# A change to a kernel

A Trainium2 kernel in Tile for eight cores. Each change is traced through the code before it is run; then its result is given, and at the end why.

## The inputs

From the reference program:

~~~python
D_MODEL = 1024
BATCH = 1
SEQ = 1024
DEPTH = 1
CHUNK = 64
Q_BLOCK = 128
PLE_DIM = 256
GDN_HEADS = 4
GDN_DK = 128
GDN_DV = 128
GDN_CONV = 4
MLA_HEADS = 4
MLA_NOPE = 128
MLA_ROPE = 64
MLA_V = 128
MLA_Q_LORA = 384
MLA_KV_LORA = 256
ROPE_THETA = 10000.0
D_FF = 2816
FFN_CONV = 3
ALPHA = (2.0 * DEPTH) ** 0.25
BETA = (8.0 * DEPTH) ** -0.25
NORM_EPS = 1e-6
GDN_QK = GDN_HEADS * GDN_DK
GDN_VW = GDN_HEADS * GDN_DV
D_IN = 2 * GDN_QK + 2 * GDN_VW + 2 * GDN_HEADS + MLA_Q_LORA + MLA_KV_LORA + MLA_ROPE
D_MIX = GDN_VW + MLA_HEADS * MLA_V
kernel_name = "hybrid_gdn_mla_convffn_deepnorm"
_drawn_inputs = setup_float32
def setup_float32(seed: int = 0) -> dict:
    key = jax.random.key(0)
    ks = jax.random.split(key, 24)
    f32 = jnp.float32
    L = DEPTH
    def nrm(k, shape, scale):
        return jax.random.normal(k, shape, f32) * scale
    dt = jnp.exp(jax.random.uniform(ks[5], (L, GDN_HEADS), f32, math.log(1e-3), math.log(1e-1)))
    return {
        "x": nrm(ks[0], (BATCH, SEQ, D_MODEL), 1.0),
        "p": nrm(ks[1], (L, BATCH, SEQ, PLE_DIM), 1.0),
        "w_in": nrm(ks[2], (L, D_MODEL, D_IN), D_MODEL ** -0.5),
        "gdn_conv_w": nrm(ks[3], (L, GDN_CONV, 2 * GDN_QK + GDN_VW), GDN_CONV ** -0.5),
        "gdn_a_log": jnp.log(jax.random.uniform(ks[4], (L, GDN_HEADS), f32, 1.0, 16.0)),
        "gdn_dt_bias": dt + jnp.log(-jnp.expm1(-dt)),
        "gdn_norm_g": 1.0 + nrm(ks[6], (L, GDN_DV), 0.02),
        "mla_q_norm_g": 1.0 + nrm(ks[7], (L, MLA_Q_LORA), 0.02),
        "mla_w_q_up": nrm(ks[8], (L, MLA_Q_LORA, MLA_HEADS * (MLA_NOPE + MLA_ROPE)), MLA_Q_LORA ** -0.5),
        "mla_kv_norm_g": 1.0 + nrm(ks[9], (L, MLA_KV_LORA), 0.02),
        "mla_w_kv_up": nrm(ks[10], (L, MLA_KV_LORA, MLA_HEADS * (MLA_NOPE + MLA_V)), MLA_KV_LORA ** -0.5),
        "w_out": nrm(ks[11], (L, D_MIX, D_MODEL), BETA * D_MIX ** -0.5),
        "ln1_g": 1.0 + nrm(ks[12], (L, D_MODEL), 0.02),
        "ln1_b": nrm(ks[13], (L, D_MODEL), 0.02),
        "ffn_w_up": nrm(ks[14], (L, D_MODEL, 2 * D_FF), D_MODEL ** -0.5),
        "ffn_conv_w": nrm(ks[15], (L, FFN_CONV, 2 * D_FF), FFN_CONV ** -0.5),
        "ffn_conv_b": nrm(ks[16], (L, 2 * D_FF), 0.01),
        "ffn_w_down": nrm(ks[17], (L, D_FF, D_MODEL), BETA * D_FF ** -0.5),
        "ple_w_gate": nrm(ks[18], (L, D_MODEL, D_MODEL), D_MODEL ** -0.5),
        "ple_b_gate": nrm(ks[19], (L, D_MODEL), 0.01),
        "ple_w_proj": nrm(ks[20], (L, PLE_DIM, D_MODEL), BETA * PLE_DIM ** -0.5),
        "ln2_g": 1.0 + nrm(ks[21], (L, D_MODEL), 0.02),
        "ln2_b": nrm(ks[22], (L, D_MODEL), 0.02),
    }
def setup_float32(seed=0):
    import zlib
    import numpy as np
    out = dict(_drawn_inputs(seed))
    spreads = {}
    factors = {'gdn_a_log': 2.87,
     'gdn_norm_g': 39.16,
     'mla_q_norm_g': 8.0,
     'mla_kv_norm_g': 8.0,
     'ln1_g': 2.844,
     'ln1_b': 2.722,
     'ffn_conv_b': 8.0,
     'ple_b_gate': 200.0,
     'ln2_g': 20.707,
     'ln2_b': 21.331}
    for name, (base, spread) in spreads.items():
        noise = np.random.default_rng([zlib.crc32(name.encode()), seed]).standard_normal(out[name].shape)
        drawn = base * np.exp(spread * noise) if base else spread * noise
        out[name] = __import__('jax').numpy.asarray(drawn.astype(out[name].dtype))
    for name, factor in factors.items():
        out[name] = (out[name] * factor).astype(out[name].dtype)
    return out
def setup_inputs():
    return {k: jnp.asarray(v).astype(jnp.bfloat16) for k, v in setup_float32(0).items()}
~~~

## The kernel

This version passes the check below. Parts that the changes do not touch are left out, as marked.

~~~python
import ml_dtypes
import numpy as np
import concourse.bass as bass
from concourse import mybir
from concourse.libnrt import PhysicalAddress, get_dma_mask_from_physical, logical_to_physical_core_id
F32 = mybir.dt.float32
BF = mybir.dt.bfloat16
ALU = mybir.AluOpType
ACT = mybir.ActivationFunctionType
AX = mybir.AxisListType
RG = [list(range(8))]
ALPHA = 2.0**0.25
EPS = 1e-6
BIG = 1e30
SC = 192.0**-0.5
DUMP = None
KB = 1024
def input_shard_spec():
    return {"p": (None, None, ("core_a", "core_b", "hbm"), None)}
def _bf(a):
    return np.ascontiguousarray(a).astype(ml_dtypes.bfloat16)
def _tables():
    i = np.arange(128)
    t, s = i[:, None], i[None, :]
    blk = lambda n: (t // n) == (s // n)
    mats = [np.eye(128)]
    mats.append((t <= s) * 1.0)
    mats.append(np.where(s >= t, 0.0, -BIG))
    mats.append((blk(8) & (s > t)) * 1.0)
    mats.append((blk(8) & (s < t)) * 1.0)
    for n in (8, 16, 32, 64):
        mats.append((blk(2 * n) & (t // n % 2 == 0) & (s // n % 2 == 1)) * -1.0)
    constb = _bf(np.concatenate(mats, 1))
    inv = 10000.0 ** (-np.arange(0, 64, 2, dtype=np.float64) / 64)
    ang = np.arange(1024)[:, None] * inv[None, :]
    cos, sin = np.cos(ang), np.sin(ang)
    ropet = np.concatenate([cos, sin], 1).astype(np.float32)
    ct = np.concatenate([cos, cos], 1).T.reshape(64, 8, 128).transpose(1, 0, 2)
    st = np.concatenate([-sin, sin], 1).T.reshape(64, 8, 128).transpose(1, 0, 2)
    ropef = np.stack([ct, st], 2).reshape(8 * 64, 2 * 128).astype(np.float32)
    key_chunk = np.arange(1024) // 64
    mk = np.zeros((8, 2, 1024))
    for c in range(8):
        for r in range(2):
            mk[c, r] = np.where(key_chunk <= 2 * c + r, 0.0, -BIG)
    ind = np.zeros((2, 4, 128))
    ind[0, :, :64] = 1
    ind[1, :, 64:] = 1
    sel = np.zeros((8, 128, 9))
    for c in range(8):
        if c > 0:
            sel[c, :, c - 1] = 1
            sel[c, :, 8] = 1
    return constb, ropet, ropef, _bf(mk.reshape(16, 1024)), _bf(ind), sel.reshape(8 * 128, 9).astype(np.float32)
def _lowest(mask, n):
    ids = [e for e in range(16) if mask >> e & 1][:n]
    assert len(ids) == n
    return sum(1 << e for e in ids)
class _Region:
    def __init__(self, pool, base, end):
        self.pool, self.at, self.end = pool, base, end
    def tile(self, shape, dtype, name, bufs=1):
        n = 4 if dtype == F32 else 2
        for d in shape[1:]:
            n *= d
        n = (n + 31) // 32 * 32
        off = self.at
        self.at += n * bufs
        assert self.at <= self.end, (name, self.at, self.end)
        return self.pool.tile(shape, dtype, name=name, offset=off, bufs=bufs), off
def kernel(tc, ins, outs):
    nc = tc.nc
    V, S, G, T = nc.vector, nc.scalar, nc.gpsimd, nc.tensor
    ins = {k: v[tuple(slice(None) for _ in v.shape)] for k, v in ins.items()}
    I = {k: v[0] for k, v in ins.items()}
    pid = nc.sync.partition_id()
    constb_h, ropet_h, ropef_h, mk_h, ind_h, sel_h = [nc.inline_tensor(a, name=f"tbl{i}") for i, a in enumerate(_tables())]
    sync_dep = mybir.DependencyInfo(mybir.DependencyClass.Sync, mybir.DependencyReason.DATA)
    def dump(name, ap):
        if DUMP is not None:
            DUMP(nc, name, ap)
    def mm(out, l, r, start, stop, **kw):
        return T.matmul(out, l, r, start=start, stop=stop, **kw)
    def bc(ap, axis, n):
        a = ap.unsqueeze(axis)
        sh = list(a.shape)
        sh[axis] = n
        return a.to_broadcast(sh)
    nosync = mybir.DependencyInfo(mybir.DependencyClass.NoSync, mybir.DependencyReason.DATA)
    def after(inst, prev):
        tc.add_manual_dep(inst.ins, prev.ins.name, nosync, reason="activation table order")
        return inst
    def last_send():
        return next(i.name for i in reversed(nc.cur_bb.bb.instructions) if type(i).__name__.startswith("InstRemoteDMABroadcast"))
    flat = lambda t: t[:].rearrange("p a b -> p (a b)")
    bulk = []
    def ld(dst, src, behind=None):
        i = nc.sync.dma_start(out=dst, in_=src)
        if behind is not None:
            tc.add_manual_dep(i.ins, behind, sync_dep, reason="leave the queue to the exchange")
        if len(bulk) >= 3:
            tc.add_manual_dep(i.ins, bulk[-3], sync_dep, reason="keep the queue short ahead of the exchanges")
        bulk.append(i.ins.name)
    with tc.sbuf_pool(name="sb", bufs=1) as pool, tc.psum_pool(name="psA", bufs=4) as psA, tc.psum_pool(
        name="psB", bufs=1
    ) as psB:
        def bankA():
            return psA.tile([128, 512], F32, name="bankA")
        def bankB():
            return psB.tile([128, 512], F32, name="bankB", bufs=4, offset=0)
        def tbankA():
            return psA.tile([128, 8, 128], BF, name="tbankA", tag="bankA")
        def tbankB():
            return psB.tile([128, 8, 128], BF, name="tbankB", tag="bankB", bufs=4, offset=0)
        oA, oB = 0, 13 * KB
        oC = oB + 32 * KB
        oD = oC + 16 * KB
        oE = oD + 44160
        top = 212800
        RA = _Region(pool, oA, oB)
        A = lambda shape, dt, name: RA.tile(shape, dt, name)[0]
        x_t = A([128, 1024], BF, "x_t")
        cb = A([128, 9, 128], BF, "cb")
        sel = A([128, 9], F32, "sel")
        colsE = A([128, 48], F32, "colsE")
        colsF = A([128, 22], F32, "colsF")
        colsL = A([128, 176], F32, "colsL")
        bgate = A([1, 1024], BF, "bgate")
        pp = A([128, 1024], BF, "pp")
        catT = A([128, 8, 128], BF, "catT")
        ones = A([128, 128], BF, "ones")
        eps_c = A([128, 1], F32, "eps_c")
        hl128 = A([128, 1], F32, "hl128")
        ident = cb[:, 0, :]
        Uinc = cb[:, 1, :]
        at = lambda shape, dt, name, off: pool.tile(shape, dt, name=name, offset=off)
        WUP = [128, 8, 2, 256]
        w_out = at([128, 8, 1024], BF, "w_out", oB)
        w_pg = at([128, 8, 1024], BF, "w_pg", oB + 16 * KB)
        wup, wdn = [None] * 11, [None] * 11
        for j in range(2):
            wup[j] = at(WUP, BF, f"wup{j}", oC + j * 8 * KB)
        w_k = at([128, 8, 512], BF, "w_k", oD)
        w_ab = at([128, 8, 704], BF, "w_ab", oD + 8192)
        w_v = at([128, 8, 512], BF, "w_v", oD + 19584)
        w_q = at([128, 8, 512], BF, "w_q", oD + 27776)
        w_z = at([128, 8, 512], BF, "w_z", oD + 35968)
        def load_wup(j, off=None, behind=None):
            if off is not None:
                wup[j] = at(WUP, BF, f"wup{j}", off)
            for g in range(2):
                c0 = g * 2816 + j * 256
                ld(wup[j][:, :, g, :], I["ffn_w_up"][:, c0 : c0 + 256].rearrange("(k p) n -> p k n", p=128), behind)
        def load_wdn(j):
            wdn[j] = at([128, 2, 1024], BF, f"wdn{j}", oE + (j + (j > 4)) * 4 * KB)
            ld(wdn[j][:], I["ffn_w_down"][j * 256 : (j + 1) * 256, :].rearrange("(k p) n -> p k n", p=128))
        eG1, eG2, eM, eC = oE, oE + 31 * KB, oE + 54 * KB, oE + 86 * KB
        R1, R2, RM, RC = (
            _Region(pool, eG1, eG2),
            _Region(pool, eG2, eM),
            _Region(pool, eM, eC),
            _Region(pool, eC, top),
        )
        G1 = lambda shape, dt, name, bufs=1: R1.tile(shape, dt, name, bufs)[0]
        G2 = lambda shape, dt, name, bufs=1: R2.tile(shape, dt, name, bufs)[0]
        M = lambda shape, dt, name, bufs=1: RM.tile(shape, dt, name, bufs)[0]
        C = lambda shape, dt, name, bufs=1: RC.tile(shape, dt, name, bufs)[0]
        Q4 = [128, 4, 128]
        V.memset(ones[:], 1.0)
        V.memset(eps_c[:], EPS)
        V.memset(hl128[:], float(-0.5 * np.log(128.0)))
        i_set6a = S.preload_act_table_set("natural_log_exp_and_others")
        diag_, oDiag = RC.tile([128, 6144], BF, "diag")
        diag = diag_[:].rearrange("p (i j c) -> p i j c", j=4, c=128)
        pT = C([128, 12, 131], BF, "pT")
        xT = C([128, 8, 131], BF, "xT")
        halo, oHalo = RM.tile([3, 1024], BF, "halo")
        def load_win(tl, a, b, t0=0):
            ld(tl[:, :, t0 : t0 + b - a], I["w_in"][:, a:b].rearrange("(k p) n -> p k n", p=128))
        rowsE = M([48, 128], BF, "rowsE")
        rowsF = M([22, 128], BF, "rowsF")
        rowsL = M([88, 2, 128], BF, "rowsL")
        ropet = M([128, 64], F32, "ropet")
        ad = M([128, 2, 4], BF, "ad")
        w_b8 = M([128, 8, 8], BF, "w_b8")
        qr = M([66, 4, 128], BF, "qr")
        KR = M([66, 1024], BF, "KR")
        nc.sync.dma_start(out=x_t[:], in_=I["x"][bass.ds(pid * 128, 128), :])
        nc.sync.dma_start(out=cb[:, 0, :], in_=constb_h[:, 0:128])
        nc.sync.dma_start(out=w_b8[:], in_=I["w_in"][:, 2048:2056].rearrange("(k p) n -> p k n", p=128))
        nc.sync.dma_start(out=rowsE[:], in_=I["gdn_conv_w"].rearrange("t (c f) -> (t c) f", f=128))
        nc.sync.dma_start(out=halo[:], in_=I["x"][bass.ds((pid * 128 + 1021) % 1024, 3), :])
        nc.sync.dma_start(out=sel[:], in_=sel_h[bass.ds(pid * 128, 128), :])
        load_win(w_k, 512, 1024)
        nc.sync.dma_start(out=cb[:, 1:9, :], in_=constb_h[:, 128:1152].rearrange("p (a b) -> p a b", b=128))
        load_win(w_v, 1024, 1536)
        load_win(w_ab, 2056, 2760)
        nc.sync.dma_start(out=ropet[:], in_=ropet_h[bass.ds(pid * 128, 128), :])
# ... lines 199 to 201 left out
        G.dma_start(out=ad[:, 0, :], in_=ins["gdn_a_log"].to_broadcast([128, 4]))
        G.dma_start(out=ad[:, 1, :], in_=ins["gdn_dt_bias"].to_broadcast([128, 4]))
        G.dma_start(out=rowsF[0:3, :], in_=ins["mla_q_norm_g"].rearrange("o (c f) -> (o c) f", f=128))
        G.dma_start(out=rowsF[3:5, :], in_=ins["mla_kv_norm_g"].rearrange("o (c f) -> (o c) f", f=128))
        G.dma_start(out=rowsF[5:6, :], in_=ins["gdn_norm_g"])
        G.dma_start(out=rowsF[6:14, :], in_=ins["ln1_g"].rearrange("o (c f) -> (o c) f", f=128))
        G.dma_start(out=rowsF[14:22, :], in_=ins["ln1_b"].rearrange("o (c f) -> (o c) f", f=128))
# ... lines 209 to 211 left out
        w_pp, oPP = RM.tile([128, 2, 1024], BF, "w_pp")
# ... lines 213 to 218 left out
        ld(w_pp[:], I["ple_w_proj"].rearrange("(k p) n -> p k n", p=128))
        def load_w_out(h, behind=None):
            ld(w_out[:, 4 * h : 4 * h + 4, :], I["w_out"][512 * h : 512 * h + 512, :].rearrange("(k p) n -> p k n", p=128), behind)
        def load_w_pg(h, behind=None):
            ld(w_pg[:, 4 * h : 4 * h + 4, :], I["ple_w_gate"][512 * h : 512 * h + 512, :].rearrange("(k p) n -> p k n", p=128), behind)
        load_w_out(0)
# ... lines 225 to 228 left out
        nc.sync.dma_start(out=bgate[:], in_=ins["ple_b_gate"])
        manual = tc.manual_schedule(engines={mybir.EngineType.PE})
        manual.__enter__()
        def warmup(n):
            warm = bankB()
            for _ in range(n):
                mm(warm[:, 0:128], ones[:], ones[:], True, True)
        warmup(24)
        tb = tbankA()
# ... lines 238 to 245 left out
        for k in range(8):
            T.transpose(th[:, k, 0:3], halo[:, k * 128 : (k + 1) * 128], cb[0:3, 0, 0:3])
        V.tensor_scalar(xT[:, :, 0:3], th[:, :, 0:3], sel[:, 8:9], None, ALU.mult)
        warmup(40)
        colsEb = C([128, 48], BF, "colsEb")
        V.tensor_copy(colsEb[:], colsE[:])
        def make_diag(base, eng):
            cw_ = colsEb[:].rearrange("p (j i) -> p i j", i=12)[:, base : base + 4, :]
            for d in range(4):
                eng.tensor_tensor(diag[:, base + d], bc(ident, 1, 4), bc(cw_[:, d, :], 2, 128), ALU.mult)
# ... lines 256 to 258 left out
        f512 = lambda name: pool.tile([128, 512], F32, name=name, tag="f512", offset=oF, bufs=3)
# ... lines 260 to 274 left out
        def conv(base, bank, grp, st):
            if grp[0] == 0:
                st["cv"] = bank()
            cv = st["cv"]
            for d in grp:
                for j in range(4):
                    mm(cv[:, d * 128 : (d + 1) * 128], diag[:, base + d, j, :], pT[:, base + d, j : j + 128], j == 0, j == 3)
        def silu_into(dst, src):
            e1, l1 = f512("e1"), f512("l1")
            S.activation(e1[:], src, ACT.Exp, scale=-1.0)
            S.activation(l1[:], e1[:], ACT.Ln, bias=1.0)
            S.activation(e1[:], l1[:], ACT.Exp, scale=-1.0)
            V.tensor_tensor(dst, src, e1[:], ALU.mult)
        kT = G1(Q4, BF, "kT")
        sk, sv, sq_ = {}, {}, {}
# ... lines 290 to 292 left out
        ab = G1([128, 8], F32, "ab")
        V.tensor_tensor(ab[:, 0:4], ps_ab[:, 0:4], ad[:, 1, :], ALU.add)
        V.tensor_scalar(ab[:, 4:8], ps_ab[:, 4:8], -1.0, None, ALU.mult)
        nab = G1([128, 8], F32, "nab")
        V.scalar_tensor_tensor(nab[:], ab[:], -1.0, ab[:], ALU.mult, ALU.min)
        after(S.activation(nab[:], nab[:], ACT.Exp), i_set6a)
        S.activation(nab[:], nab[:], ACT.Ln, bias=1.0)
        sp = G1([128, 8], F32, "sp")
        V.scalar_tensor_tensor(sp[:], ab[:], 0.0, nab[:], ALU.max, ALU.add)
        ea = G1([128, 4], F32, "ea")
        i_ea = after(S.activation(ea[:], ad[:, 0, :], ACT.Exp), i_set6a)
        g = G1([128, 4], F32, "g")
        V.scalar_tensor_tensor(g[:], sp[:, 0:4], -1.0, ea[:], ALU.mult, ALU.mult)
        sb = G1([128, 4], F32, "sb")
        i_sb = S.activation(sb[:], sp[:, 4:8], ACT.Exp, scale=-0.5)
        ghl = G1([128, 2, 4], BF, "ghl")
        V.tensor_copy(ghl[:, 0, :], g[:])
# ... lines 310 to 320 left out
        cc = G1([128, 8], F32, "cc")
        V.tensor_copy(cc[:], ps_c[:, 0:8])
        ngc = G1([128, 4], F32, "ngc")
        V.tensor_scalar(ngc[:], cc[:, 0:4], -1.0, None, ALU.mult)
        V.tensor_copy(gB[:].rearrange("p a b c -> p (a b) c"), bc(ghl[:].rearrange("p a b -> p (a b)"), 2, 128))
        ps_sb = bankB()
        for h in range(4):
            mm(ps_sb[:, h * 128 : (h + 1) * 128], sbB[:, h, :], ident, True, True)
        conv(4, bankA, (0, 1, 2, 3), sk)
        i_set18 = after(after(S.preload_act_table_set("silu_and_others"), i_sb), i_ea)
        i_silu = after(S.activation(flat(kT), sk["cv"][:], ACT.Silu), i_set18)
        i_set6 = after(S.preload_act_table_set("natural_log_exp_and_others"), i_silu)
        ps_rq = bankA()
        for h in range(4):
            o = ps_rq[:, h * 128 : (h + 1) * 128]
            mm(o, gB[:, 0, h, :], Uinc, True, False)
            mm(o, gB[:, 1, h, :], Uinc, False, False)
            mm(o, ident, cb[:, 2, :], False, True)
        sq = G1(Q4, BF, "sq")
        V.tensor_tensor(sq[:], kT[:], kT[:], ALU.mult)
        proj(8, w_v, bankB, (0,), sv)
        ps_ss = bankA()
        mm(ps_ss[:], ones[:], flat(sq), True, True)
        lnr = f512("lnr")
        after(S.activation(lnr[:], ps_ss[:], ACT.Ln, bias=eps_c[:]), i_set6)
        rk = f512("rk")
        S.activation(rk[:], lnr[:], ACT.Exp, scale=-0.5)
        ksb = f512("ksb")
        V.tensor_tensor(ksb[:], ps_sb[:], flat(kT), ALU.mult)
# ... lines 350 to 352 left out
        for h in range(4):
            after(S.activation(Eq[:, h, :], ps_rq[:, h * 128 : (h + 1) * 128], ACT.Exp, bias=ngc[:, h : h + 1]), i_set6)
        ex = G2([128, 12], F32, "ex")
        kdl = G1([128, 4], F32, "kdl")
        V.tensor_tensor(kdl[:], cc[:, 4:8], cc[:, 0:4], ALU.subtract)
        after(S.activation(ex[:, 0:8], cc[:], ACT.Exp), i_set6)
        after(S.activation(ex[:, 8:12], kdl[:], ACT.Exp), i_set6)
        proj(8, w_v, bankB, (1, 2), sv)
        tbe = tbankA()
# ... lines 362 to 374 left out
        KV = at([128, 8, 640], BF, "KV", oD + 8192)
        pst = {}
        def f_lat(nm, a, b, c0, c1):
            if a == 0:
                pst[nm] = bankB()
            for k in range(a, b):
                mm(pst[nm][:, 0 : c1 - c0], xT[:, k, 3:131], w_ab[:, k, c0:c1], k == 0, k == 7)
        def f_kv():
# ... lines 383 to 385 left out
            S.activation(junk[:, 0:256], ps_kv[:, 0:256], ACT.Square, accum_out=st[:, 0:1])
            S.activation(st[:, 1:2], st[:, 0:1], ACT.Ln, scale=1.0 / 256, bias=eps_c[:])
            S.activation(st[:, 2:3], st[:, 1:2], ACT.Exp, scale=-0.5)
            V.tensor_scalar(kvs[:, 0:256], ps_kv[:, 0:256], st[:, 2:3], None, ALU.mult)
            cos_, sin_ = ropet[:, 0:32], ropet[:, 32:64]
            G.tensor_tensor(rt[:, 0, :], kvf[:, 256:288], cos_, ALU.mult)
# ... lines 392 to 394 left out
            G.tensor_tensor(kr[:, 0:32], rt[:, 0, :], rt[:, 1, :], ALU.subtract)
            G.tensor_tensor(kr[:, 32:64], rt[:, 2, :], rt[:, 3, :], ALU.add)
        def f_cq():
            f_lat("cq", 6, 8, 0, 384)
            ps_cq = pst["cq"]
            S.copy(abq[:], ps_cq[:, 0:384])
            rF = tbankB()
            T.transpose(rF[:, 0, 0:22], rowsF[:], cb[0:22, 0, 0:22])
            V.tensor_copy(colsF[:], rF[:, 0, 0:22])
        def f_tbl():
            tbl = tbankB()
            for l in range(2):
                T.transpose(tbl[:, l, :], kvs[:, l * 128 : (l + 1) * 128], ident)
            T.transpose(tbl[0:64, 2, :], kr[:], ident)
            V.tensor_copy(kvs[:, 256:512], tbl[:, 0:2, :].rearrange("p a b -> p (a b)"))
            V.tensor_copy(kvs[0:64, 512:640], tbl[0:64, 2, :])
            with tc.collective(replica_groups=RG, shared_outs=[KV[:]], sems=1) as c1:
                (r1,) = c1.sems
                c1.remote_dma_broadcast_einops(KV[:], kvs[:], remote_sem=r1, repeat="R p f -> S p R f")
                c1.wait_inc(r1, 16, acquire=[KV[:]])
        rhsu, oRhsu = R2.tile([128, 4, 256], BF, "rhsu")
        kdq = G2([128, 4, 256], BF, "kdq")
# ... lines 417 to 419 left out
        egr, oEgr = R2.tile(Q4, BF, "egr")
# ... lines 421 to 423 left out
        def f_tbk():
            tbk = tbankB()
            for h in range(4):
                T.transpose(tbk[:, h, :], kp[:, h, :], ident)
            V.tensor_tensor(rhsu[:, :, 0:128], tbk[:, 0:4, :], bc(ex[:, 0:4], 2, 128), ALU.mult)
            V.tensor_tensor(kdq[:, :, 0:128], tbk[:, 0:4, :], bc(ex[:, 8:12], 2, 128), ALU.mult)
        def f_r0():
            ps_r0 = bankB()
            for h in range(4):
                o = ps_r0[:, h * 128 : (h + 1) * 128]
                mm(o, gB[:, 0, h, :], Uinc, True, False)
                mm(o, gB[:, 1, h, :], Uinc, False, True)
            S.activation(flat(egr), ps_r0[:], ACT.Exp)
        G.tensor_tensor(base[:, :, 0:128], bc(ident, 1, 4), bc(ex[:, 4:8], 2, 128), ALU.mult)
        def f_tbv():
            tbv = tbankB()
            for h in range(4):
                T.transpose(tbv[:, h, :], vT[:, h, :], ident)
            V.tensor_tensor(rhsu[:, :, 128:256], tbv[:, 0:4, :], bc(sb[:], 2, 128), ALU.mult)
        def f_qk():
            ps_qk = bankB()
            for h in range(4):
                mm(ps_qk[:, h * 128 : (h + 1) * 128], kp[:, h, :], qT[:, h, :], True, True)
            V.tensor_tensor(kdq[:, :, 128:256], ps_qk[:].rearrange("p (a b) -> p a b", b=128), Eq[:], ALU.mult)
        def f_qn():
            ps_qn = bankB()
            for h in range(4):
                mm(ps_qn[:, h : h + 1], qsq[:, h, :], ones[:, 0:1], True, True)
            S.activation(rq[:], ps_qn[:, 0:4], ACT.Ln, bias=eps_c[:])
            S.activation(rq[:], rq[:], ACT.Exp, scale=-0.5, bias=hl128[:])
        cqh, oCqh = RM.tile([128, 384], BF, "cqh")
# ... lines 455 to 459 left out
        qa, oQA = RM.tile([128, 2, 4, 128], BF, "qa")
# ... lines 461 to 474 left out
        def f_wkT():
            tbw = tbankB()
            for h in range(4):
                for l in range(2):
                    T.transpose(tbw[:, h * 2 + l, :], w_kv[:, l, h * 256 : h * 256 + 128], ident)
            S.copy(wkT[:], tbw[:])
        def f_qnope():
            ps = bankB()
            for h in range(4):
                for k in range(3):
                    mm(ps[:, h * 128 : (h + 1) * 128], w_qu[:, k, h * 192 : h * 192 + 128], cqT[:, k, :], k == 0, k == 2)
            S.copy(flat(qn), ps[:])
        def f_qrope(i):
            ps = bankB()
            for h in range(4):
                for k in range(3):
                    l = w_qu[:, k, h * 192 + 128 : h * 192 + 192] if i == 0 else wqs[:, k, h, :]
                    mm(ps[0:64, h * 128 : (h + 1) * 128], l, cqT[:, k, :], k == 0, k == 2)
            rr[i] = f512(f"rr{i}")[0:64, :].rearrange("p (a b) -> p a b", b=128)
            V.tensor_tensor(rr[i], ps[0:64, :].rearrange("p (a b) -> p a b", b=128), bc(ropef[:, i, :], 1, 4), ALU.mult)
            if i == 1:
                V.tensor_tensor(qr[0:64], rr[0], rr[1], ALU.add)
        def f_qa(l):
            ps = bankB()
            for h in range(4):
                mm(ps[:, h * 128 : (h + 1) * 128], wkT[:, h * 2 + l, :], qn[:, h, :], True, True)
            S.activation(qa[:, l].rearrange("p a b -> p (a b)"), ps[:], ACT.Copy, scale=colsF[:, 3 + l : 4 + l])
        ps_zt = {}
        def f_z(a, b):
            if a == 0:
                ps_zt["z"] = bankA()
            for k in range(a, b):
                mm(ps_zt["z"][:], xT[:, k, 3:131], w_z[:, k, :], k == 0, k == 7)
            if b == 8:
                silu_into(flat(gz), ps_zt["z"][:])
        def f_conv(base, g, st_, dst=None):
            conv(base, bankB, g, st_)
            if dst is not None:
                silu_into(flat(dst), st_["cv"][:])
        def f_qdone():
            V.tensor_tensor(base[:, :, 128:256], qT[:], egr[:], ALU.mult)
            S.activation(flat(qsq), flat(qT), ACT.Square)
            f_qk()
        def f_pp(n):
            if n == 0:
                tb = tbankB()
                for k in range(2):
                    T.transpose(tb[:, k, :], p_t[:, k * 128 : (k + 1) * 128], ident)
                V.tensor_copy(ptT[:], tb[:, 0:2, :])
                return
            ps = bankB()
            for k in range(2):
                mm(ps[:], ptT[:, k, :], w_pp[:, k, (n - 1) * 512 : n * 512], k == 0, k == 1)
            S.copy(pp[:, (n - 1) * 512 : n * 512], ps[:])
        def f_conv(base, g, st_, dst=None):
            conv(base, bankB, g, st_)
            if dst is not None:
                silu_into(flat(dst), st_["cv"][:])
        def f_qdone():
            V.tensor_tensor(base[:, :, 128:256], qT[:], egr[:], ALU.mult)
            S.activation(flat(qsq), flat(qT), ACT.Square)
            f_qk()
# ... lines 537 to 569 left out
        def fillt(cols):
            owed[0] += cols
            while fills and owed[0] >= fills[0][0] // 2:
                c, fn = fills.pop(0)
                owed[0] -= c
                fn()
            if not fills:
                owed[0] = 0
# ... lines 578 to 583 left out
        GT = G1(Q4, BF, "GT")
        CT = [G1(Q4, BF, f"CT{l}") for l in range(4)]
# ... lines 586 to 590 left out
        R1.at += 2 * 2 * 1024 + 2 * 512
        assert R1.at <= oF, (R1.at - eG1)
        NN, W2, W4, XX = [None] * 2, [None] * 2, [None] * 2, [None] * 2
        def newXX(p):
            return pool.tile([128, 2, 2, 128], BF, name=f"XX{p}", tag=f"XX{p}", offset=oXX + p * 2048, bufs=2)
        def cp(p, dst, src):
            if p == 0:
                V.tensor_copy(dst, src)
            else:
                S.copy(dst, src)
        Y = [[at(P2, BF, f"Y{p}{l}", oY + (p * 4 + l) * 512) for l in range(4)] for p in range(2)]
        for p in range(2):
# ... lines 603 to 605 left out
        for p in range(2):
            hs_ = slice(2 * p, 2 * p + 2)
            pg3 = ps_g[p][:, 0:256].rearrange("p (a b) -> p a b", b=128)
            NN[p] = at([128, 2, 2, 128], BF, f"NN{p}", oNN + p * 1024)
# ... lines 610 to 618 left out
        def rg(ps, k, d):
            return ps[:, (k * 2 + d) * 128 : (k * 2 + d + 1) * 128]
        def apply(p, left, rt_):
            ps = bankA()
            mm(ps[:], ident, f4(left), True, False)
            for d in range(2):
                mm(rg(ps, 0, d), left[:, 1, d, :], rt_(d), False, False)
                mm(rg(ps, 1, d), rt_(d), left[:, 1, d, :], False, d == 1)
            nx = newXX(p)
            cp(p, f4(nx), ps[:])
            return nx
        for p in range(2):
            ps = bankA()
            for d in range(2):
                mm(rg(ps, 0, d), NN[p][:, 1, d, :], NN[p][:, 0, d, :], True, True)
                mm(rg(ps, 1, d), NN[p][:, 0, d, :], NN[p][:, 1, d, :], True, True)
            W2[p] = at([128, 2, 2, 128], BF, f"W2{p}", oNN + 2048 + p * 1024)
            cp(p, f4(W2[p]), ps[:])
            fillt(700)
        for p in range(2):
            ps = bankA()
            for d in range(2):
                mm(ps[:, d * 128 : (d + 1) * 128], W2[p][:, 1, d, :], W2[p][:, 0, d, :], True, True)
            W4[p] = at(P2, BF, f"W4{p}", oNN + 4096 + p * 512)
            cp(p, flat(W4[p]), ps[:, 0:256])
# ... lines 644 to 648 left out
        def blocks(ap, n, odd):
            v = ap.rearrange("p h (m e n) -> p h m e n", e=2, n=n)
            return v[:, :, :, odd, :]
        def blk1(ap, n, odd):
            return ap.rearrange("p (m e n) -> p m e n", e=2, n=n)[:, :, odd, :]
        for l in range(4):
            n = 8 << l
            pair = lambda t: t.rearrange("p (h m n) -> p h m n", h=2, n=n)
            for p in range(2):
                ps = bankA()
                for d in range(2):
                    mm(ps[:, d * 64 : (d + 1) * 64], CT[l][:, 2 * p + d, :], blk1(XX[p][:, 0, d, :], n, 0), True, True)
                cp(p, blocks(Y[p][l][:], n, 0), pair(ps[:, 0:128]))
            fillt(500)
            for p in range(2):
                ps = bankA()
                for kind in ((0, 1) if l < 3 else (1,)):
                    X = XX[p][:, kind]
                    o = ps[:, kind * 128 : kind * 128 + 128]
                    if p:
                        mm(o, ident, blocks(X, n, kind), True, False)
                    for d in range(2):
                        if kind == 0:
# ... lines 672 to 675 left out
                for kind in ((0, 1) if l < 3 else (1,)):
                    X = blocks(XX[p][:, kind], n, kind)
                    o = pair(ps[:, kind * 128 : kind * 128 + 128])
                    if p == 0:
                        V.tensor_tensor(X, o, X, ALU.add)
                    else:
                        S.copy(X, o)
            fillt(900)
        while any(fn is f_tbv for _, fn in fills):
# ... lines 685 to 688 left out
        for p in range(2):
            ps = bankA()
            for d in range(2):
                mm(ps[:, d * 256 : (d + 1) * 256], XX[p][:, 1, d, :], rhsu[:, 2 * p + d, :], True, True)
            pv = ps[:].rearrange("p (a b) -> p a b", b=256)
            V.tensor_scalar(wn[:, p * 2 : p * 2 + 2, :], pv[:, :, 0:128], -1.0, None, ALU.mult)
            S.copy(uu[:, p * 2 : p * 2 + 2, :], pv[:, :, 128:256])
        fillt(900)
# ... lines 697 to 699 left out
        for h in range(4):
            o = psa[:, h * 128 : (h + 1) * 128]
            mm(o, ident, base[:, h, 0:128], True, False)
            mm(o, wn[:, h, :], kdq[:, h, 0:128], False, True)
        psb = bankA()
        for h in range(4):
            mm(psb[:, h * 128 : (h + 1) * 128], kdq[:, h, 0:128], uu[:, h, :], True, True)
        sv_ = snd[:].rearrange("p (h v) f -> p h v f", v=2)
        pa3 = psa[:].rearrange("p (a b) -> p a b", b=128)
# ... lines 709 to 711 left out
        AB, oAB = R2.tile([128, 8, 192], BF, "AB")
        with tc.collective(replica_groups=RG, shared_outs=[AB[:]], sems=1) as c2:
            (r2,) = c2.sems
            c2.remote_dma_broadcast_einops(AB[:], snd[:], remote_sem=r2, rearrange="R p S f -> S p R f")
            t2 = last_send()
            c2.wait_inc(r2, 16, acquire=[AB[:]])
        load_w_out(1, t2)
        load_w_pg(0, t2)
        def f_C():
            psc = bankA()
            for h in range(4):
                o = psc[:, h * 128 : (h + 1) * 128]
                mm(o, ident, base[:, h, 128:256], True, False)
                mm(o, wn[:, h, :], kdq[:, h, 128:256], False, True)
            S.copy(flat(CTt), psc[:])
        fills.append((1024, f_C))
# ... lines 728 to 731 left out
        for n in range(1, 7):
            ps = bankA()
            mm(ps[:, 0:64], AB[:, n, 0:128], Sall[:, n, :], True, True)
            V.tensor_tensor(Sall[:, n + 1, :], ps[:, 0:64], AB[:, n, 128:192], ALU.add)
            fillt(700)
        Sin = G2([128, 8, 64], BF, "Sin")
        with tc.collective(replica_groups=RG, shared_outs=[Sin[:]], sems=1) as c3:
            (r3,) = c3.sems
            c3.remote_dma_broadcast_einops(Sin[:], Sall[:], remote_sem=r3, rearrange="R p S f -> S p R f")
            t3 = last_send()
            c3.wait_inc(r3, 16, acquire=[Sin[:]])
        while fills:
            fills.pop(0)[1]()
        V.tensor_copy(KR[0:64, :].rearrange("p (r f) -> p r f", f=128), KV[0:64, :, 512:640])
        PTP = at([128, 6144], BF, "PTP", oDiag)
        PT = PTP[:, 0:4096].rearrange("p (b a c) -> p b a c", a=8, c=128)
# ... lines 748 to 752 left out
        def scores(h):
            sc = psB.tile([128, 1024], F32, name=f"sc{h % 2}", offset=(h % 2) * 4096)
            for n in range(2):
                o = sc[:, n * 512 : (n + 1) * 512]
                for l in range(2):
                    mm(o, qa[:, l, h, :], KV[:, n * 4 : n * 4 + 4, 256 + l * 128 : 384 + l * 128], l == 0, False)
                mm(o, qr[:, h, :], KR[:, n * 512 : (n + 1) * 512], False, True)
            V.reduce_max(mx[:, h, 0:1], sc[:], AX.X)
            V.tensor_scalar(mx[:, h, 1:2], mx[:, h, 0:1], -SC, None, ALU.mult)
            P = Ps[h]
            S.activation(P, sc[:], ACT.Exp, bias=mx[:, h, 1:2], scale=SC, accum_out=mx[:, h, 2:3])
            V.reciprocal(mx[:, h, 3:4], mx[:, h, 2:3])
            V.tensor_scalar(P, P, mx[:, h, 3:4], None, ALU.mult)
        def trans(h):
            P = Ps[h]
            tb = tbankA()
            for r in range(8):
                T.transpose(tb[:, r, :], P[:, r * 128 : (r + 1) * 128], ident)
            if h % 2:
                V.tensor_copy(PT[:, h], tb[:])
            else:
                S.copy(PT[:, h], tb[:])
        def olat(h):
            ps = bankA()
            for l in range(2):
                for r in range(8):
                    mm(ps[:, l * 128 : (l + 1) * 128], KV[:, r, l * 128 : (l + 1) * 128], PT[:, h, r, :], r == 0, r == 7)
            V.tensor_tensor(ol[:, h], ps[:, 0:256].rearrange("p (a b) -> p a b", b=128), bc(colsF[:, 3:5], 2, 128), ALU.mult)
        def wvup(h):
            ps = bankA()
            for l in range(2):
                mm(ps[:, 0:128], w_kv[:, l, h * 256 + 128 : h * 256 + 256], ol[:, h, l, :], l == 0, l == 1)
            S.copy(catT[:, 4 + h, :], ps[:, 0:128])
# ... lines 786 to 789 left out
        for j in range(2):
            load_wup(j, None, t3)
        lnbc = at([128, 2, 1024], BF, "lnbc", oE + 20 * KB)
        for n, nm in ((0, "g"), (1, "b")):
# ... lines 794 to 804 left out
        for h in range(4):
            mm(ps_o[:, h * 128 : (h + 1) * 128], kdq[:, h, 128:256], uu[:, h, :], h == 0, False, skip_group_check=True)
        for h in range(4):
            mm(
# ... lines 809 to 812 left out
                h == 3,
                skip_group_check=True,
            )
        osq = f512("osq")
        S.activation(osq[:], ps_o[:], ACT.Square)
        so = G2([128, 4, 4], F32, "so")
        V.tensor_reduce(so[:, 0, :], osq[:].rearrange("p (a b) -> p a b", b=128), AX.X, ALU.add)
        V.tensor_tensor(so[:, 0, :], so[:, 0, :], rq[:], ALU.mult)
        V.tensor_tensor(so[:, 0, :], so[:, 0, :], rq[:], ALU.mult)
        S.activation(so[:, 1, :], so[:, 0, :], ACT.Ln, scale=1.0 / 128, bias=eps_c[:])
        S.activation(so[:, 2, :], so[:, 1, :], ACT.Exp, scale=-0.5)
        V.tensor_tensor(so[:, 3, :], so[:, 2, :], rq[:], ALU.mult)
        og = G2(Q4, BF, "og")
        for h in range(4):
            V.scalar_tensor_tensor(
                og[:, h, :], ps_o[:, h * 128 : (h + 1) * 128], so[:, 3, h : h + 1], gz[:, h, :], ALU.mult, ALU.mult
            )
        olat(1)
        trans(2)
        wvup(0)
        wvup(1)
        tbo = tbankA()
        for h in range(4):
            T.transpose(tbo[:, h, :], og[:, h, :], ident)
        V.tensor_scalar(catT[:, 0:4, :], tbo[:, 0:4, :], colsF[:, 5:6], None, ALU.mult)
        trans(3)
        olat(2)
        olat(3)
        wvup(2)
        wvup(3)
        tb = tbankB()
        for n in range(2):
            T.transpose(tb[:, n, 0:88], rowsL[:, n, :], cb[0:88, 0, 0:88])
        V.tensor_copy(colsL[:].rearrange("p (a b) -> p a b", b=88), tb[:, 0:2, 0:88])
        manual.__exit__(None, None, None)
        RL = _Region(pool, oE + 48 * KB, eC)
        L = lambda shape, dt, name, bufs=1: RL.tile(shape, dt, name, bufs)[0]
        load_wup(6, oD + 8192)
        for j in range(5, 11):
            load_wdn(j)
        load_wup(7, eC)
        load_wup(8, eC + 8 * KB)
        y1, oY1 = RL.tile([128, 1024], F32, "y1")
        bs = L([128, 2, 6], F32, "bs")
        mv = L([128, 4], F32, "mv")
        for n in range(2):
            ps = bankA()
            for i, k in enumerate(range(8)):
                mm(ps[:], catT[:, k, :], w_out[:, k, n * 512 : (n + 1) * 512], i == 0, i == 7)
            sl = slice(n * 512, (n + 1) * 512)
            V.scalar_tensor_tensor(y1[:, sl], x_t[:, sl], ALPHA, ps[:], ALU.mult, ALU.add)
            V.bn_stats(bs[:, n, :], y1[:, sl])
        V.bn_aggr(mv[:, 0:2], bs[:].rearrange("p a b -> p (a b)"))
        S.activation(mv[:, 2:3], mv[:, 1:2], ACT.Ln, bias=eps_c[:])
        S.activation(mv[:, 3:4], mv[:, 2:3], ACT.Exp, scale=-0.5)
        xh = L([128, 1024], BF, "xh")
        for n in range(2):
            sl = slice(n * 512, (n + 1) * 512)
            V.tensor_scalar(xh[:, sl], y1[:, sl], mv[:, 0:1], mv[:, 3:4], ALU.subtract, ALU.mult)
        hW = L([128, 8, 130], BF, "hW")
        tbs = [tbankA(), tbankA()]
        for k in range(8):
            T.transpose(tbs[k // 4][:, k % 4, :], xh[:, k * 128 : (k + 1) * 128], ident)
        for k in (0, 4, 1, 5, 2, 6, 3, 7):
            src = tbs[k // 4][:, k % 4, :]
            if k < 4:
                V.tensor_scalar(hW[:, k, 2:130], src, colsF[:, 6 + k : 7 + k], colsF[:, 14 + k : 15 + k], ALU.mult, ALU.add)
            else:
                i_ln1 = S.activation(hW[:, k, 2:130], src, ACT.Identity, scale=colsF[:, 6 + k : 7 + k], bias=colsF[:, 14 + k : 15 + k])
        i_set18b = after(S.preload_act_table_set("silu_and_others"), i_ln1)
        lnbc2 = L([128, 2, 1024], BF, "lnbc2")
        for n, nm in ((0, "g"), (1, "b")):
# ... lines 885 to 889 left out
        hr = L([128, 8, 16], BF, "hr")
        with tc.collective(replica_groups=RG, shared_outs=[hr[:]], sems=1) as c4:
            (r4,) = c4.sems
            c4.remote_dma_broadcast_einops(hr[:], hs[:].rearrange("p a b -> p (a b)"), remote_sem=r4, repeat="R p f -> S p R f")
            t4 = last_send()
            c4.wait_inc(r4, 16, acquire=[hr[:]])
        hm = L([128, 8, 16], F32, "hm")
        V.tensor_tensor(hm[:], hr[:], bc(sel[:, 0:8], 2, 16), ALU.mult)
        hx = L([128, 16], F32, "hx")
        V.tensor_reduce(hx[:], hm[:].rearrange("p r f -> p f r"), AX.X, ALU.add)
        i_halo = V.tensor_copy(hW[:, :, 0:2], hx[:].rearrange("p (a b) -> p a b", b=2))
        hh = L([128, 1024], F32, "hh")
        base2 = hh
        th_ = L([128, 1024], F32, "th_")
        i_hh = G.tensor_tensor(hh[:], xh[:], lnbc[:, 0, :], ALU.mult)
        tc.add_manual_dep(i_hh.ins, t4, nosync, reason="the halo goes first")
        G.tensor_tensor(hh[:], hh[:], lnbc[:, 1, :], ALU.add)
        for n in range(2):
            sl = slice(n * 512, (n + 1) * 512)
            ps = bankA()
            for k in range(8):
                mm(ps[:], hW[:, k, 2:130], w_pg[:, k, sl], k == 0, False)
            mm(ps[:], ones[0:1, :], bgate[:, sl], False, True)
            after(S.activation(th_[:, sl], ps[:], ACT.Tanh, scale=0.5), i_set18b)
        aT = L([128, 22, 128], BF, "aT")
        pd = [bankB(), bankB()]
        oU, oUb, oSg = RL.at, RL.at + 3072, RL.at + 3072 + 1536
        RL.at = oSg + 768
        def cw(tap, tl):
            i = tap * 44 + tl
            return colsL[:, i : i + 1]
        def cbias(tl):
            return colsL[:, 132 + tl : 133 + tl]
        order = list(range(22))
        seen = [0]
        def down(i, banks=(0, 1)):
            for n in banks:
                mm(pd[n][:], aT[:, i, :], wdn[i // 2][:, i % 2, n * 512 : (n + 1) * 512], i == 0, i == 21)
        for q_, i in enumerate(order):
            ps = bankA()
            u = pool.tile([128, 2, 128], F32, name="u", bufs=3, offset=oU)
            ub = pool.tile([128, 2, 128], BF, name="ub", bufs=3, offset=oUb)
            for g_ in range(2):
                tl = g_ * 22 + i
                o = ps[:, g_ * 130 : (g_ + 1) * 130]
                for k in range(8):
                    mm(o, wup[i // 2][:, k, g_, (i % 2) * 128 : (i % 2 + 1) * 128], hW[:, k, :], k == 0, k == 7)
                S.activation(u[:, g_, :], o[:, 2:130], ACT.Identity, scale=cw(2, tl), bias=cbias(tl))
                V.scalar_tensor_tensor(u[:, g_, :], o[:, 1:129], cw(1, tl), u[:, g_, :], ALU.mult, ALU.add)
                V.scalar_tensor_tensor(ub[:, g_, :], o[:, 0:128], cw(0, tl), u[:, g_, :], ALU.mult, ALU.add)
            sg = pool.tile([128, 128], BF, name="sg", bufs=3, offset=oSg)
            i_sl = S.activation(sg[:], ub[:, 0, :], ACT.Silu)
            G.tensor_tensor(aT[:, i, :], sg[:], ub[:, 1, :], ALU.mult)
            if 2 <= q_ < 21:
                down(q_ - 2)
            if q_ == 5:
                for n in range(2):
                    sl = slice(n * 512, (n + 1) * 512)
                    G.tensor_scalar(th_[:, sl], th_[:, sl], 0.5, 0.5, ALU.mult, ALU.add)
                    G.tensor_tensor(th_[:, sl], th_[:, sl], pp[:, sl], ALU.mult)
            if q_ == 16:
                for n in range(2):
                    sl = slice(n * 512, (n + 1) * 512)
                    after(V.scalar_tensor_tensor(base2[:, sl], hh[:, sl], ALPHA, th_[:, sl], ALU.mult, ALU.add), i_halo)
        for n in range(2):
            for i in (19, 20, 21):
                down(i, (n,))
        after(S.preload_act_table_set("natural_log_exp_and_others"), i_sl)
        y2 = at([128, 1024], F32, "y2", oY1)
        for n in range(2):
            sl = slice(n * 512, (n + 1) * 512)
            V.tensor_tensor(y2[:, sl], pd[n][:], base2[:, sl], ALU.add)
            V.bn_stats(bs[:, n, :], y2[:, sl])
        V.bn_aggr(mv[:, 0:2], bs[:].rearrange("p a b -> p (a b)"))
        S.activation(mv[:, 2:3], mv[:, 1:2], ACT.Ln, bias=eps_c[:])
        S.activation(mv[:, 3:4], mv[:, 2:3], ACT.Exp, scale=-0.5)
        orow = outs[0][0].rearrange("(r p) n -> p r n", p=128)
        evs = [at([128, 8, 256], BF, f"every{n}", oD + n * 4 * KB) for n in range(4)]
        fins = [L([128, 256], BF, f"fin{n}") for n in range(4)]
        for n in range(4):
            sl = slice(n * 256, (n + 1) * 256)
            V.scalar_tensor_tensor(y2[:, sl], y2[:, sl], mv[:, 0:1], lnbc2[:, 0, sl], ALU.subtract, ALU.mult)
            V.scalar_tensor_tensor(fins[n][:], y2[:, sl], mv[:, 3:4], lnbc2[:, 1, sl], ALU.mult, ALU.add)
        with tc.collective(replica_groups=RG, shared_outs=[e[:] for e in evs], sems=4) as c5:
            for arm in tc.SwitchCoreId([mybir.EngineType.Pool, mybir.EngineType.SP], n=256):
                rank = arm.logical % 8
                place = lambda r: logical_to_physical_core_id(arm.logical - rank + r, arm.node_id_4, trn_type="TRN2")
                engines = lambda src: _lowest(get_dma_mask_from_physical(src, place(0)), 8)
                to = PhysicalAddress.from_phys(place(0), node_id=arm.node_id_4)
                for n in range(4):
                    c5.remote_dma(
                        evs[n][:, rank, :],
                        fins[n][:],
                        remote_sem=c5.sems[n],
                        pid=to.pnc,
                        routing_id=to.rid,
                        dma_engine_mask=engines(place(rank)),
                    )
                if rank == 0:
                    for n in range(4):
                        c5.wait_inc(c5.sems[n], 64, acquire=[evs[n][:]])
                        nc.sync.dma_start(out=orow[:, :, n * 256 : (n + 1) * 256], in_=evs[n][:])
~~~

## The check

Each version is built for the chip and then run in the instruction-level simulator with its race detector on. The run must end, and the outputs must be finite and agree with the reference within bounds. A version can fail by a data race, a semaphore race, a deadlock, NaN or inf, wrong values, a read of memory that it has not written, or a refusal by the build. The simulator fills memory that was never written with NaN and refuses most reads of bytes that still belong to an earlier tile. Tile gives a tile its slot at its first write; tiles of one tag take their slots in the order in which the code first writes them, while other ready work may be reordered; a deadlock over slots is found when the kernel is built.

## Change 1, to the kernel above

~~~diff
--- before.py
+++ after.py
@@ -52,10 +52,6 @@
             sel[c, :, c - 1] = 1
             sel[c, :, 8] = 1
     return constb, ropet, ropef, _bf(mk.reshape(16, 1024)), _bf(ind), sel.reshape(8 * 128, 9).astype(np.float32)
-def _lowest(mask, n):
-    ids = [e for e in range(16) if mask >> e & 1][:n]
-    assert len(ids) == n
-    return sum(1 << e for e in ids)
 class _Region:
     def __init__(self, pool, base, end):
         self.pool, self.at, self.end = pool, base, end
@@ -844,7 +840,6 @@
         for n in range(2):
             T.transpose(tb[:, n, 0:88], rowsL[:, n, :], cb[0:88, 0, 0:88])
         V.tensor_copy(colsL[:].rearrange("p (a b) -> p a b", b=88), tb[:, 0:2, 0:88])
-        manual.__exit__(None, None, None)
         RL = _Region(pool, oE + 48 * KB, eC)
         L = lambda shape, dt, name, bufs=1: RL.tile(shape, dt, name, bufs)[0]
         load_wup(6, oD + 8192)
@@ -922,9 +917,11 @@
             return colsL[:, 132 + tl : 133 + tl]
         order = list(range(22))
         seen = [0]
-        def down(i, banks=(0, 1)):
-            for n in banks:
-                mm(pd[n][:], aT[:, i, :], wdn[i // 2][:, i % 2, n * 512 : (n + 1) * 512], i == 0, i == 21)
+        def down(i, a, b):
+            n, o = a // 512, a % 512
+            mm(
+                pd[n][:, o : o + b - a], aT[:, i, :], wdn[i // 2][:, i % 2, a:b], i == 0, i == 21, skip_group_check=True
+            )
         for q_, i in enumerate(order):
             ps = bankA()
             u = pool.tile([128, 2, 128], F32, name="u", bufs=3, offset=oU)
@@ -940,8 +937,10 @@
             sg = pool.tile([128, 128], BF, name="sg", bufs=3, offset=oSg)
             i_sl = S.activation(sg[:], ub[:, 0, :], ACT.Silu)
             G.tensor_tensor(aT[:, i, :], sg[:], ub[:, 1, :], ALU.mult)
-            if 2 <= q_ < 21:
-                down(q_ - 2)
+            if q_ >= 2:
+                down(q_ - 2, 0, 512)
+                if q_ < 6:
+                    down(q_ - 2, 512, 1024)
             if q_ == 5:
                 for n in range(2):
                     sl = slice(n * 512, (n + 1) * 512)
@@ -951,18 +950,24 @@
                 for n in range(2):
                     sl = slice(n * 512, (n + 1) * 512)
                     after(V.scalar_tensor_tensor(base2[:, sl], hh[:, sl], ALPHA, th_[:, sl], ALU.mult, ALU.add), i_halo)
-        for n in range(2):
-            for i in (19, 20, 21):
-                down(i, (n,))
-        after(S.preload_act_table_set("natural_log_exp_and_others"), i_sl)
+        down(20, 0, 512)
+        for i in range(4, 15):
+            down(i, 512, 1024)
+        down(21, 0, 512)
+        for a in (512, 768):
+            for i in range(15, 22):
+                down(i, a, a + 256)
+        manual.__exit__(None, None, None)
         y2 = at([128, 1024], F32, "y2", oY1)
-        for n in range(2):
-            sl = slice(n * 512, (n + 1) * 512)
-            V.tensor_tensor(y2[:, sl], pd[n][:], base2[:, sl], ALU.add)
-            V.bn_stats(bs[:, n, :], y2[:, sl])
-        V.bn_aggr(mv[:, 0:2], bs[:].rearrange("p a b -> p (a b)"))
-        S.activation(mv[:, 2:3], mv[:, 1:2], ACT.Ln, bias=eps_c[:])
-        S.activation(mv[:, 3:4], mv[:, 2:3], ACT.Exp, scale=-0.5)
+        bs2 = L([128, 4, 6], F32, "bs2")
+        V.tensor_tensor(y2[:, 0:512], pd[0][:], base2[:, 0:512], ALU.add)
+        for n in range(4):
+            sl = slice(n * 256, (n + 1) * 256)
+            if n > 1:
+                V.tensor_tensor(y2[:, sl], pd[1][:, (n - 2) * 256 : (n - 1) * 256], base2[:, sl], ALU.add)
+            V.bn_stats(bs2[:, n, :], y2[:, sl])
+        V.bn_aggr(mv[:, 0:2], bs2[:].rearrange("p a b -> p (a b)"))
+        G.tensor_scalar(mv[:, 3:4], mv[:, 1:2], EPS, -0.5, ALU.add, ALU.pow)
         orow = outs[0][0].rearrange("(r p) n -> p r n", p=128)
         evs = [at([128, 8, 256], BF, f"every{n}", oD + n * 4 * KB) for n in range(4)]
         fins = [L([128, 256], BF, f"fin{n}") for n in range(4)]
@@ -974,7 +979,7 @@
             for arm in tc.SwitchCoreId([mybir.EngineType.Pool, mybir.EngineType.SP], n=256):
                 rank = arm.logical % 8
                 place = lambda r: logical_to_physical_core_id(arm.logical - rank + r, arm.node_id_4, trn_type="TRN2")
-                engines = lambda src: _lowest(get_dma_mask_from_physical(src, place(0)), 8)
+                engines = lambda src: get_dma_mask_from_physical(src, place(0))
                 to = PhysicalAddress.from_phys(place(0), node_id=arm.node_id_4)
                 for n in range(4):
                     c5.remote_dma(
@@ -987,5 +992,5 @@
                     )
                 if rank == 0:
                     for n in range(4):
-                        c5.wait_inc(c5.sems[n], 64, acquire=[evs[n][:]])
+                        c5.wait_inc(c5.sems[n], sum(engines(place(r)).bit_count() for r in range(8)), acquire=[evs[n][:]])
                         nc.sync.dma_start(out=orow[:, :, n * 256 : (n + 1) * 256], in_=evs[n][:])
~~~

### Trace

1. The hunks, in order.
   - `_lowest` is deleted.
   - `manual.__exit__` moves from after the `colsL` copy to after the last `down`, so the PE keeps code order through output projection, LN1, gate and FFN.
   - `down(i, a, b)` takes a column range. It writes `pd[a // 512]`, with `skip_group_check=True`.
   - In the loop, `down(q_-2, 0, 512)` runs for q_ >= 2, and `down(q_-2, 512, 1024)` only for q_ of 2 to 5.
   - The tail issues the remaining `down` calls. The final table preload, `Ln` and `Exp` go.
   - `bs2` [128,4,6] is new. Statistics are taken over 256 columns, and `G.tensor_scalar` with `pow` writes `mv[:, 3:4]`.
   - `engines` returns the whole mask, and the wait target becomes a sum of bit counts.

2. `_lowest`: does a use survive? Its only printed call was in `engines`, which is replaced. `manual` is still entered once and left once, before `y2` and the final collective. `f_cqT`, `f_kv` and `proj` are partly left out, and nothing is guessed about them.

3. Can a longer fixed PE order close a cycle? From the old exit the order is: two `w_out` groups, eight transposes into two `tbankA`, two gate groups, then 22 FFN trips with `down` between.
   - `bankA` has four slots. The `w_out` banks are released by `V.scalar_tensor_tensor(y1...)`, and the transpose banks by the eight V/S copies into `hW`. The gate banks go with `Tanh`, each FFN bank with the six V/S operations on it. None of these readers needs a later PE instruction.
   - FFN trip 0 reads `hW[:, k, :]`, including columns 0:2 from `i_halo`, which waits for `c4`. The `hs` source lines are left out. The send precedes the FFN in code, and the gate matmuls read only 2:130. Every core reaches `c4` without needing its own FFN, so cores do not wait on each other in a ring here.

4. Does some `down` stand before its own producer? Trip 2 emits FFN(2), then `down(0)`, needing `aT[:,0]` from trip 0's GpSimd multiply. Trip 5 emits `down(3)`, trip 21 `down(19)`. The tail has `down(20)`, needing trip 20, then eleven older ones, then `down(21)`. Each `aT` slice comes from matmuls earlier in PE order. `u`, `ub` and `sg` rotate over three slots through V, S and G readers only. No cycle follows.

5. Are loads blocked by the delayed second half? `wdn` 2 to 10 stay live longer. Their bytes are oE to oE+20K for j 0 to 4 and oE+24K to oE+48K for j 5 to 10. `lnbc` fills the gap at oE+20K, `RL` begins at oE+48K, and `evs` cover oD to oD+16K, below oE = oD+44160. Nothing printed is placed over a `wdn` after its load. The lines that place `wup` 2 to 5, 9 and 10 are left out or not shown.

6. Coverage of `pd[0]`: i = 0 to 19 in the loop, then 20 and 21. All 22 come once, with start at i=0 and stop at 21. Coverage of `pd[1]`: i = 0 to 3 in trips 2 to 5, 4 to 14 at full width, 15 to 21 on columns 0:256 and again on 256:512. With a=768, `n=1`, `o=256`, and the operand slice is 768:1024, 256 wide. Every column sums 22 terms.

7. Could a start flag wipe a partial sum? The Trainium skill's PSUM page states that `first_mm` clears the bits of the whole 2 KiB bank on the written quadrants. In `pd[1]` only `down(0, 512, 1024)` has start set, and it writes all 512 columns. The later half-width matmuls have start false and find bits set, so they add. Stop has no effect on data, per the same page. `pd[0]` and `pd[1]` are separate one-bank tiles.

8. A bank conflict: V reads `pd[1][:, 0:256]` for n=2 while the PE might still write columns 256:512. In code all 14 narrow `down` calls precede this read. Tile orders accesses of one bank by two engines within a tensor, so the read waits for the last matmul there. The early read of `pd[0]` beside writes to `pd[1]` touches another bank.

9. Space: `RL` spans 48K to 86K, 38912 bytes. Printed tiles: y1 4096, bs 64, mv 32, xh 2048, hW 2080, lnbc2 4096, hr 256, hm 512, hx 64, hh 4096, th_ 4096, aT 5632, u 3072, ub 1536, sg 768, fins 2048, bs2 96. The sum is 34592. `hs`, allocated on a left-out line, is 32 bytes by its use as 16 bf16 values. That makes 34624, leaving 4288.

10. Statistics: for n=0 and 1, `y2` columns 0:512 were written by the first add; for n=2 and 3 the add is in the same trip with `pd[1]` offsets 0 and 256. Four equal groups of 256 fill 24 values for `bn_aggr`, giving the mean and variance of 1024. All `bs2` bytes are written before the read.

11. Is the GpSimd operation sound? Input and output are SBUF fp32 [128,1], so the no-PSUM rule is met. The value is (var + 1e-6)^-0.5, the same as exp(-0.5·ln(var+eps)). The Trainium skill does not say whether GpSimd has `pow`; this stays a small risk. The variance of real rows is positive, so no NaN arises. `mv[:, 2:3]` has no reader left after LN1, and `mv[:, 3:4]` reaches V through a tracked dependency. No activation follows the removed preload.

12. Semaphores: formerly eight senders on eight engines met a target of 64, one increment per engine. The DMA page likewise has each participating engine post a +1. Now sender r uses `engines(place(r))`, and rank 0 sums `engines(place(r)).bit_count()` over the same r with the same `place(0)`. If every mask has 16 bits the target is 128; if masks differ by sender the sum still follows. Four separate semaphores keep the quarters apart. The old shift-and-mask shows the mask is integer-like, and the old assert shows at least eight bits. Only how the helper treats a wide mask is unseen.

13. Weighing: no printed line yields a fault. The riskiest new access is the read of half of `pd[1]` beside split-column accumulation, closed by the code order of all `down` calls before `y2` and by the single start at i=0. Residual doubts are `pow` on GpSimd and the mask width. The forecast is that the version passes.

Verdict before the run: it passes the check (chance of passing: 85 in 100).

### Result

The version was refused by the build.

~~~text
AssertionError: tensor_scalar on nc.gpsimd: op0=add and op1=pow must each be one of bypass, add, subtract, mult, max, min, is_equal, is_gt, is_ge, is_le, is_lt, the Pool engine's TENSOR_SCALAR op set (neuron-cc: NCC_IXCG966 "Instruction engine check failed (Pool)"; a bit-vector op pair is a Vector-engine-only form there, NCC_IBIR766). not_equal and the bit-vector ops run on nc.vector.tensor_scalar; divide, pow, mod and abs_max on neither engine's tensor_scalar
~~~

## Trying a fix

The build refuses `G.tensor_scalar(mv[:, 3:4], mv[:, 1:2], EPS, -0.5, ALU.add, ALU.pow)`: on `nc.gpsimd` op0=add is in the permitted set, but op1=pow is not. The message adds that `pow` runs on neither engine's `tensor_scalar`, so moving the line to `V` would fail too. The change set this off when it replaced the last `Ln` and `Exp`. Step 11 checked the value and the memory and left `pow` as a small risk. The other printed GpSimd `tensor_scalar`, on `th_`, uses mult and add, which are listed. A repair must supply (var + eps)^-0.5 with permitted operations. The `Ln`/`Exp` pair supplies it and already does so for LN1. It also needs back the table preload that the change removed, because the silu set is active after the last `Silu`.

~~~diff
--- before.py
+++ after.py
@@ -968,5 +968,7 @@
             V.bn_stats(bs2[:, n, :], y2[:, sl])
         V.bn_aggr(mv[:, 0:2], bs2[:].rearrange("p a b -> p (a b)"))
-        G.tensor_scalar(mv[:, 3:4], mv[:, 1:2], EPS, -0.5, ALU.add, ALU.pow)
+        i_set6b = after(S.preload_act_table_set("natural_log_exp_and_others"), i_sl)
+        after(S.activation(mv[:, 2:3], mv[:, 1:2], ACT.Ln, bias=eps_c[:]), i_set6b)
+        S.activation(mv[:, 3:4], mv[:, 2:3], ACT.Exp, scale=-0.5)
         orow = outs[0][0].rearrange("(r p) n -> p r n", p=128)
         evs = [at([128, 8, 256], BF, f"every{n}", oD + n * 4 * KB) for n in range(4)]
~~~

No `pow` remains. The preload follows `i_sl`, `Ln` follows the preload, and `Exp` follows `Ln` through `mv[:, 2:3]`, so both find their table set. The column is already allocated and `eps_c` is still live, so no space total moves. The column sums, `bs2` and the exit of the manual schedule stay as changed. The refusal may have hidden a fault in the full DMA masks, their summed count or the longer fixed PE order; steps 3, 4 and 12 speak for those. Chance of passing: 82 in 100.

The patched version passed the check.

The run confirms that replacing the `pow` line removes the refusal and that no further fault shows in the check; the patched version was not run on a chip. The patch cures the fault. It gives up one part of the change, the removal of the final table preload, `Ln` and `Exp`. The try says that the repair "needs back the table preload". That is more than is shown: the ScalarE page of the Trainium skill has the compiler back end put a table load before every activation that needs one. No run kept the final `Ln` and `Exp` and left out the explicit preload, so the need for it is not shown.

## Why change 1 failed

The message decides the case: an operation must be in the set that the engine's own instruction form accepts, and for `tensor_scalar` on GpSimd that is tested while the instruction is being built. Before the change the power of -0.5 was formed on ScalarE by `Ln` and `Exp` after a table preload, so no GpSimd operation beyond the listed ones was asked for.

On a chip. The build refuses this version, so no program exists and nothing reaches a chip.

The trace in hindsight. Step 11 is the one that failed. It checked memory, shape and value, then kept the unsettled legality of `pow` as "a small risk". Step 13 is false for the same reason: it says "no printed line yields a fault" and forecasts a pass, though the `pow` line is printed and is what the build refuses. The printed code gave a warning. Every printed `G.tensor_tensor` uses `mult`, `add` or `subtract`, and `ALU.pow` appears nowhere else in the printed code of the failing version. That pointed to the risk; the list of operations itself is in the message.

Steps 6, 7 and 9 hold on recount: `pd[1]` has one start and 22 terms per column, and the printed `RL` tiles sum to 34592 bytes. Step 12 rests on masks whose widths are not printed; the patched version keeps those lines and passed.

To carry over. When a change moves arithmetic to another engine, check each ALU operation against what that engine's exact instruction form accepts: `pow` is refused in `tensor_scalar` on GpSimd, and by the message on VectorE too.
